# A change to a kernel

A Trainium2 kernel in raw Bass. Each change is traced through the code before it is run; then its result is given, and at the end why.

## The inputs

From the reference program:

~~~python
D_MODEL = 1024
BATCH = 1
SEQ = 256
DEPTH = 2
DEC_BATCH = 8
DEC_SEQ = 1
PAST_LEN = 2048
PAGE_SIZE = 128
D_POOL = D_MODEL // 2
N_POOL_GROUPS = 4
POOL_GROUP = D_POOL // N_POOL_GROUPS
POOL_WINDOWS = (2, 4, 8, 16)
POOL_BUF = max(POOL_WINDOWS) - 1
D_CONV = D_MODEL // 2
CONV_WIDTH = 31
CONV_BUF = CONV_WIDTH - 1
D_LRU = D_MODEL // 2
N_LRU_BLOCKS = 8
LRU_BLOCK = D_LRU // N_LRU_BLOCKS
LRU_CONV_WIDTH = 4
LRU_CONV_BUF = LRU_CONV_WIDTH - 1
LRU_C = 8.0
N_BRANCH = 3
IN_COLS = D_POOL + 2 * D_CONV + 2 * D_LRU + N_BRANCH * D_MODEL
D_FF = 2816
N_EXPERTS = 8
TOP_K = 2
D_EXPERT = 3584
N_DENSE = (DEPTH + 1) // 2
N_MOE = DEPTH // 2
ALPHA = (2.0 * DEPTH) ** 0.25
BETA = (8.0 * DEPTH) ** -0.25
LN_EPS = 1e-5
kernel_name = "hybrid_pool_conformer_rglru_decoder_step"
~~~

The reference program's inputs, by name, type and shape:

~~~text
x_prompt: float32 [1, 256, 1024]
x_sample: float32 [8, 1, 1024]
state_pool: float32 [2, 8, 15, 512]
state_conv: float32 [2, 8, 30, 512]
state_lru_conv: float32 [2, 8, 3, 512]
state_lru_h: float32 [2, 8, 512]
w_in: float32 [2, 1024, 5632]
b_gate: float32 [2, 3072]
w_pool: float32 [2, 4, 128, 128]
pool_scale: float32 [2, 512]
conv_w: float32 [2, 31, 512]
conv_b: float32 [2, 512]
conv_ln_g: float32 [2, 512]
conv_ln_b: float32 [2, 512]
lru_conv_w: float32 [2, 4, 512]
lru_conv_b: float32 [2, 512]
lru_wa: float32 [2, 8, 64, 64]
lru_ba: float32 [2, 512]
lru_wx: float32 [2, 8, 64, 64]
lru_bx: float32 [2, 512]
lru_lambda: float32 [2, 512]
w_br_pool: float32 [2, 512, 1024]
w_br_conv: float32 [2, 512, 1024]
w_br_lru: float32 [2, 512, 1024]
w_out: float32 [2, 1024, 1024]
ln1_g: float32 [2, 1024]
ln1_b: float32 [2, 1024]
ln2_g: float32 [2, 1024]
ln2_b: float32 [2, 1024]
ffn_w_gate: float32 [1, 1024, 2816]
ffn_w_up: float32 [1, 1024, 2816]
ffn_w_down: float32 [1, 2816, 1024]
moe_router: float32 [1, 1024, 8]
moe_w_gate: float32 [1, 8, 1024, 3584]
moe_w_up: float32 [1, 8, 1024, 3584]
moe_w_down: float32 [1, 8, 3584, 1024]
~~~

## The kernel

This version passes the check below. Parts that the changes do not touch are left out, as marked.

~~~python
from contextlib import ExitStack
import concourse.bass as bass
from concourse import mybir
P = 128
D = 1024
KT = D // P
TP, NS_ = 256, 8
T = TP + NS_
L = 2
C4 = 4
DB = C4 * P
CW, LW, PW = 31, 4, 16
# ... lines 13 to 21 left out
TAPS_AT = [(0, 0), (0, 2), (2, 3), (3, 8), (8, 13), (13, 17), (17, 18), (18, 18), (18, 22), (22, 27), (27, 31)] + [(0, 0)] * 5
AHEAD = 5
# ... lines 24 to 33 left out
C_ID, C_IO, C_TR, C_IC, C_IX, C_ALL = 0, P, P + CAP, 2 * P + CAP, 2 * P + CAP + 64, 2 * P + CAP + 72
# ... lines 35 to 130 left out
def trunk_kernel(nc, A, O):
    place, base = psum_plan()
    order = visit_order()
    with ExitStack() as ctx:
# ... lines 135 to 155 left out
        consts = sb("consts", [P, C_ALL])
        ident = consts[:, C_ID:C_ID + P]
        iota = consts[:, C_IO:C_IO + CAP]
        tri = consts[:, C_TR:C_TR + P]
        inv_cnt = consts[:, C_IC:C_IC + 64].rearrange("p (g w) -> p g w", g=4)
        idx_w = consts[:, C_IX:C_IX + NE]
        ones_d = sb("ones_d", [P, P])
# ... lines 163 to 172 left out
        warm = sb("warm", [P, 24])
# ... lines 174 to 548 left out
        def _(pe):
# ... lines 550 to 600 left out
            def stats(q, tiles):
# ... lines 602 to 604 left out
                for j in range(NSUM, KT):
                    end = j == KT - 1
                    read_out(pe, tiles[j])
                    if end:
                        pe.wait_ge(S["zadd"], (q + 1) * (NSUM - 1))
                        mm(bank(msq)[:, 0:T], ones_d[:, :], zsqsum, start=False, stop=False, skip_group_check=True)
                    t = mm(bank(mean)[:, 0:T], ones_d[:, :], z[:, j, :], start=(j == NSUM), stop=end,
# ... lines 612 to 615 left out
                    t = mm(bank(msq)[:, 0:T], ones_d[:, :], zsq[:, j, :], start=(j == NSUM), stop=end,
# ... lines 617 to 619 left out
                    if j == NSUM:
                        pe.wait_ge(S["zsum_ready"], (q + 1) * (NSUM - 1))
                        mm(bank(mean)[:, 0:T], ones_d[:, :], zsum, start=False, stop=False, skip_group_check=True)
# ... lines 623 to 639 left out
            for l in range(L):
                b0 = mixer_piece(l)
                for s, what in enumerate(IN_ORDER):
# ... lines 643 to 645 left out
                    for half in range(2):
                        n = b0 + 2 * s + half
# ... lines 648 to 763 left out
            for i in range(3):
                n = P if i < 2 else NS_
                for q in range(i):
                    mm(rk[0:n, i * NE:(i + 1) * NE], ones_d[:, 0:n], mask[:, q, :], start=(q == 0), stop=False)
                mm(rk[0:n, i * NE:(i + 1) * NE], tri[0:n, 0:n], mask[0:n, i, :], start=(i == 0), stop=True)
            for i in range(3):
                n = P if i < 2 else NS_
                t = mm(rk[:, 3 * NE:4 * NE], ones_d[0:n, :], mask[0:n, i, :], start=(i == 0), stop=(i == 2))
# ... lines 772 to 842 left out
                                t = mm3(ps[:, b, :], hh[:, c % 2, f * P:(f + 1) * P], hl[:, c % 2, f * P:(f + 1) * P],
                                        wh(slot, k, half * 512, half * 512 + 512, D),
                                        wl(slot, k, half * 512, half * 512 + 512, D),
                                        c == 0 and f == 0, c == NC - 1 and f == 3)
                            if c == NC - 1 and h:
                                t.then_inc(bank_full[b], 1)
                        if not (c == NC - 1 and h):
                            t.then_inc(S["part_used"], 1)
                gate_up(0)
                scatter(v, 0)
                gate_up(1, "g")
                scatter(v, 1)
                gate_up(1, "u")
                pe.wait_ge(*in_visit(bank_free, 7, v, 1))
                st = ps[:, 7, :].bitcast(F16)
                for i in range(3):
                    n = P if i < 2 else NS_
                    nc.tensor.transpose(st[:, i * P:i * P + n], onehot[0:n, i, :], ident16[0:n, 0:n])
                for i in range(3):
                    t = mm(ps[:, 7, 256:258], onehot[:, i, :], gsel[:, i, :], start=(i == 0), stop=(i == 2))
                t.then_inc(bank_full[7], 1)
                down(0)
                for c in range(2, NC):
                    gate_up(c)
                    if c < NC - 1:
                        down(c - 1)
                down(NC - 2)
                gather(v + 1, v)
                down(NC - 1)
            scatter(nv, 0)
            scatter(nv, 1)
            for j in range(KT):
                end = j == KT - 1
                pe.wait_ge(*in_visit(bank_free, 4 + j % 4, nv, j // 4))
                if j == 0:
                    pe.wait_ge(*in_visit(bank_free, 0, nv, -1))
                    pe.wait_ge(*in_visit(bank_free, 1, nv, -1))
                if j >= NSUM:
                    t = mm(ps[:, 0, 0:T], ones_d[:, :], z[:, j, :], start=(j == NSUM), stop=end,
                           skip_group_check=True)
                    if end:
                        t.then_inc(bank_full[0], 1)
                pe.wait_ge(S["zsq_ready"], 3 * KT + j + 1)
                t = mm(ps[:, 1, 0:T], ones_d[:, :], zsq[:, j, :], start=(j == 0), stop=end,
                       skip_group_check=True)
                if end:
                    t.then_inc(bank_full[1], 1)
                if j == NSUM:
                    pe.wait_ge(S["zsum_ready"], 4 * (NSUM - 1))
                    mm(ps[:, 0, 0:T], ones_d[:, :], zsum, start=False, stop=False, skip_group_check=True)
            for o, (h, i) in enumerate(OUT_ORDER):
                n = P if i < 2 else NS_
                b = 2 + o % 2
                pe.wait_ge(S["norm_ready"], KT + 4 * (h + 1))
                pe.wait_ge(*in_visit(bank_free, b, nv, o // 2 - 1))
                for k in range(4):
                    t = nc.tensor.transpose(ps[0:n, b, k * P:(k + 1) * P], x[:, 4 * h + k, i * P:i * P + n],
                                            ident)
                t.then_inc(bank_full[b], 1)
        @block.scalar
        def _(act):
            fn = nc.scalar.activation
            def hi(n):
                tiles, width = pre_piece(n)[1:]
                act.wait_ge(stage_full[n % SLOTS], 16 * (n // SLOTS + 1))
                if n >= SLOTS:
                    piece_done(act, n - SLOTS)
                fn(w_hi[:, n % SLOTS, 0:tiles * width], stage[:, n % SLOTS, 0:tiles * width], ACT.Copy,
                   scale=WS).then_inc(S["hi_done"], 1)
            def norm(q, mean, l, b):
                mean_full(act, mean)
                fn(stat[:, 0, :], mean_ap(mean), ACT.Square).then_inc(S["m2_ready"], 1)
                act.wait_ge(S["var_ready"], q + 1)
                fn(stat[:, 2, :], stat[:, 1, :], ACT.Sqrt).then_inc(S["std_ready"], 1)
                for j in range(KT):
                    act.wait_ge(S["nz_ready"], q * KT + j + 1)
                    if q < 2:
                        fn(xh[:, j, :], z[:, j, :], ACT.Identity, bias=vec_d(b, l, j)).then_inc(S["x_hi"], 1)
                    else:
                        fn(x[:, j, :], z[:, j, :], ACT.Identity, bias=vec_d(b, l, j)).then_inc(S["norm_ready"], 1)
# ... lines 923 to 929 stand in the diff
                else:
                    filled(eng, mean)
            def mean_ap(mean):
                return ps[:, mean[1], 0:T] if mean[0] == "tail" else bank(mean)[:, 0:T]
            act.dma_start(consts[:, :], A["consts"]).then_inc(S["ld_const"], 16)
            for k in range(KT):
                filled(act, ("xT", k))
                fn(xh[:, k, :], bank(("xT", k))[:, 0:T], ACT.Copy).then_inc(S["x_hi"], 1)
            for n in range(AHEAD):
                hi(n)
            def params():
                filled(act, "par512")
                fn(par[:, :, :], bank("par512")[:, 0:C4 * L * NR].rearrange("p (j r) -> p j r", j=C4),
                   ACT.Copy).then_inc(free_of("par512"), 1)
                filled(act, "par1024")
                fn(par_d[:, :, :], bank("par1024")[:, 0:KT * L * NQ].rearrange("p (j r) -> p j r", j=KT),
                   ACT.Copy).then_inc(free_of("par1024"), 1)
                read_out(act, "par512")
                read_out(act, "par1024")
            def states():
                for l_ in range(L):
                    for h in range(2):
                        n = ("st_conv", l_, h)
                        filled(act, n)
                        fn(win_s[:, l_, :, 4 * h:4 * h + 4, 0:CW - 1],
                           bank(n)[:, 0:C4 * 4 * (CW - 1)].rearrange("p (j b r) -> p j b r", j=C4, b=4),
                           ACT.Copy).then_inc(free_of(n), 1)
                    n = ("st_pool", l_)
                    filled(act, n)
                    fn(pool_s[:, l_, :, :, 0:PW - 1],
                       bank(n)[:, 0:C4 * NS_ * (PW - 1)].rearrange("p (j b r) -> p j b r", j=C4, b=NS_),
                       ACT.Copy).then_inc(free_of(n), 1)
                    n = ("st_lru", l_)
                    filled(act, n)
                    rows = bank(n)[:, 0:P].rearrange("p (j r) -> p j r", j=C4)
                    for j in range(C4):
                        fn(lru_s[:, l_, j, :, 0:LW - 1], rows[:, j, 0:24].rearrange("p (b r) -> p b r", b=NS_),
                           ACT.Copy)
                    fn(h0_s[:, l_, :, :], rows[:, :, 24:32], ACT.Copy).then_inc(free_of(n), 1)
# ... lines 969 to 976 stand in the diff
                    if s in (4, 5):
                        if l:
                            act.wait_ge(S["x_pool"], 2 * KT)
                        table(ACT.Sigmoid)
                        nm, w, out = ("ra", "lru_ba", rt) if s == 4 else ("ri", "lru_bx", ig)
                        for j in range(C4):
                            n = (nm, l, j)
                            filled(act, n)
                            fn(out[:, j, :], bank(n)[:, 0:T], ACT.Sigmoid, bias=vec(w, l, j)).then_inc(free_of(n), 1)
                    if s == 4:
                        table(ACT.Gelu_apprx_tanh)
                    if s == 6:
                        for j in range(C4):
                            n = ("pm", l, j)
                            filled(act, n)
                            fn(y_pool[:, j, :], bank(n)[:, 0:T], ACT.Copy, scale=vec("pool_scale", l, j))
                            fn(brh[:, j, :], bank(n)[:, 0:T], ACT.Copy, scale=vec("pool_scale", l, j)
                               ).then_inc(free_of(n), 1)
                    if s == 11:
                        act.wait_ge(S["conv_done"], (l + 1) * DT)
                        act.wait_ge(S["cp_ready"], (l + 1) * (C4 - DT))
                        act.wait_ge(S["cw_ready"], (l + 1) * C4)
                        fn(conv_sq, conv, ACT.Square).then_inc(S["csq_done"], 1)
                    for j in range(4):
                        name = ("mix", l, s, j)
                        o = bank(name)
                        if kind == "glu":
                            filled(act, name)
                            fn(sg[:, j, :], o[:, 0:T], ACT.Sigmoid, scale=1 / WS).then_inc(free_of(name), 1)
                        elif kind == "lru":
                            filled(act, name)
                            if j == 0:
                                act.wait_ge(S["zeroed"], l + 1)
                            fn(ulru[:, j, LW - 1:], o[:, 0:TP], ACT.Copy, scale=1 / WS)
                            fn(lru_s[:, l, j, :, LW - 1], o[:, TP:T], ACT.Copy, scale=1 / WS).then_inc(free_of(name), 1)
                        elif kind == "pool":
                            filled(act, name)
                            fn(upool[:, j, PW - 1:], o[:, 0:TP], ACT.Copy, scale=1 / WS)
                            fn(pool_s[:, l, j, :, PW - 1], o[:, TP:T], ACT.Copy, scale=1 / WS).then_inc(free_of(name), 1)
                        elif kind == "gelu":
                            filled(act, name)
                            fn(gelu[:, j, :], o[:, 0:T], ACT.Gelu_apprx_tanh, scale=1 / WS).then_inc(free_of(name), 1)
                        elif kind == "gate":
                            filled(act, name)
                            turn = {0: 0, 2: 1, 1: 2}[what[2]]
                            d = what[3] * 4 + j
                            if turn == 1:
                                read_out(act, ("mix", l, 7, d))
                            elif turn == 2:
                                act.wait_ge(S["merge_done"], l * KT + d + 1)
                            elif d == 0:
# ... lines 1028 to 1034 stand in the diff
                        act.wait_ge(S["sp_abs"], 1)
                        fn(spt[:, 1], spt[:, 0], ACT.Exp, scale=-1.0).then_inc(S["sp_exp"], 1)
                    if s == 5:
                        filled(act, ("ri", l, C4 - 1))
                        act.wait_ge(S["sp_done"], 1)
                        for j in range(C4):
                            read_out(act, ("ra", l, j))
                            fn(a_lru[:, j, :], rt[:, j, :], ACT.Exp, scale=sp8n[:, j, l:l + 1])
                            fn(rt[:, j, :], rt[:, j, :], ACT.Tanh, scale=sp4[:, j, l:l + 1]).then_inc(S["tanh_ready"], 1)
                    if s == 6:
                        act.wait_ge(S["tanh_ready"], (l + 1) * C4)
                        fn(rt, rt, ACT.Sqrt).then_inc(S["root_ready"], 1)
                    if s == 8:
                        act.wait_ge(S["hg_ready"], l + 1)
                        piece_done(act, b0 + 15)
                        for j in range(C4):
                            fn(brh[:, j, :], rq[:, j, :], ACT.Copy).then_inc(S["br_hi"], 1)
                    if s == 11:
                        filled(act, ("cmean", l))
                        fn(stat[:, 0, :], bank(("cmean", l))[:, 0:T], ACT.Square).then_inc(S["cm2_ready"], 1)
                        act.wait_ge(S["cvar_ready"], l + 1)
                        fn(stat[:, 2, :], stat[:, 1, :], ACT.Sqrt).then_inc(S["cstd_ready"], 1)
                        for j in range(C4):
                            act.wait_ge(S["cv_ready"], l * C4 + j + 1)
                            fn(conv_sq[:, j, :], conv[:, j, :], ACT.Silu, bias=vec("conv_ln_b", l, j),
                               scale=vec("conv_ln_g", l, j)).then_inc(S["silu_ready"], 1)
                        for j in range(C4):
                            act.wait_ge(S["silu_ready"], l * C4 + j + 1)
                            fn(brh[:, j, :], conv_sq[:, j, :], ACT.Copy).then_inc(S["br_hi"], 1)
                    if s == 13:
                        for d in range(KT):
                            act.wait_ge(S["mg_ready"], l * KT + d + 1)
                            fn(xh[:, d, :], merged[:, d, :], ACT.Copy).then_inc(S["mg_hi"], 1)
                        n = ("so", l)
                        filled(act, n)
                        if l:
                            act.wait_ge(S["out_dma"], 16 * (3 * L + 8 * l))
                        fn(so_out[0:81, :], bank(n)[0:81, :], ACT.Copy).then_inc(free_of(n), 1)
                    if kind == "out":
                        for j in range(4):
                            d = what[1] * 4 + j
                            read_out(act, ("mix", l, s, j))
                            fn(zsq[:, d, :], z[:, d, :], ACT.Square).then_inc(S["zsq_ready"], 1)
                norm(2 * l, ("mean", 2 * l), l, "ln1_b")
                if l == 0:
                    n = MIX
                    f = 0
                    for g, nf in enumerate(FG):
                        hi(n + AHEAD)
                        hi(n + 1 + AHEAD)
                        for j in range(nf):
                            filled(act, ("fg", g, j))
                            if g:
                                read_out(act, ("fu", g - 1, j))
                            fn(silu_d[:, j, :], bank(("fg", g, j))[:, 0:T], ACT.Silu,
                               scale=1 / WS).then_inc(free_of(("fg", g, j)), 1)
                        hi(n + 2 + AHEAD)
                        hi(n + 3 + AHEAD)
                        for j in range(nf):
                            read_out(act, ("fu", g, j))
                            fn(hdh[:, f + j, :], h_d[:, j, :], ACT.Copy).then_inc(S["f_hi"], 1)
                        n += 4
                        f += nf
                    for half in range(2):
                        for g in range(len(FG)):
                            hi(n + AHEAD)
                            n += 1
                        if half == 0:
                            table(ACT.Sqrt)
                        for j in range(4 * half, 4 * half + 4):
                            read_out(act, ("fd", j))
                            fn(zsq[:, j, :], z[:, j, :], ACT.Square).then_inc(S["zsq_ready"], 1)
                    norm(1, ("mean", 1), 0, "ln2_b")
            table(ACT.Sigmoid)
            filled(act, "logits_t")
            fn(logit_rows, bank("logits_t")[0:NE, 0:T], ACT.Copy).then_inc(free_of("logits_t"), 1)
            for i in range(3):
                n = P if i < 2 else NS_
                if i == 2:
                    act.wait_ge(S["gd_ready"], 1)
                    fn(route1[:, 4, :], route1[:, 3, :], ACT.Sigmoid)
                    fn(route1[:, 5, :], route1[:, 3, :], ACT.Sigmoid, scale=-1.0).then_inc(S["gs_ready"], 1)
# ... lines 1117 to 1143 left out
            with act.Fori(0, nv) as v:
# ... lines 1145 to 1149 left out
                for q, (kind, c, h) in enumerate(order):
                    if q + AHEAD < VISIT:
                        hi_v(q + AHEAD)
                    else:
                        with act.If(v < nv - 1):
                            hi_v(q + AHEAD)
# ... lines 1156 to 1169 left out
            table(ACT.Sqrt)
# ... lines 1171 to 1184 left out
        def _(dve):
# ... lines 1186 to 1245 left out
            V.memset(ones_d[:], 1.0 / D)
# ... lines 1247 to 1252 left out
            for n in range(AHEAD):
# ... lines 1254 to 1276 left out
            for l in range(L):
                b0 = mixer_piece(l)
                tap_at = [0] * C4
                def conv_taps(k0, k1):
                    for k in range(k0, k1):
                        for j in range(DT):
                            w = conv_tap(l, j, k)
                            src = glu[:, j, k:k + TP]
                            if k == 0:
                                i = V.tensor_scalar(conv[:, j, 0:TP], src, w, vec("conv_b", l, j), ALU.mult, ALU.add)
                            else:
                                own.after(tap_at[j])
                                i = V.scalar_tensor_tensor(conv[:, j, 0:TP], src, w, conv[:, j, 0:TP],
                                                           ALU.mult, ALU.add)
                            if k == CW - 1:
                                i.then_inc(S["conv_done"], 1)
                            else:
                                tap_at[j] = own.did(i)
                def merge(s, done, then=None):
                    for d in range(KT):
                        name = ("mix", l, s, d)
                        read_out(dve, ("mix", l, s - 2 + d // 4, d % 4))
                        filled(dve, name)
                        out = gates if done else merged
                        V.scalar_tensor_tensor(out[:, d, :], bank(name)[:, 0:T], 1 / WS, gates[:, d, :], ALU.mult,
                                               ALU.mult).then_inc(free_of(name), 1)
                        if done and d:
                            merge_sum(s, d - 1, done)
                        if then and d > 1:
                            then(d - 2)
                    if done:
                        merge_sum(s, KT - 1, done)
                    if then:
                        then(KT - 2)
                        then(KT - 1)
                def merge_sum(s, d, done):
                    read_out(dve, ("mix", l, s, d))
                    V.tensor_tensor(merged[:, d, :], merged[:, d, :], gates[:, d, :], ALU.add).then_inc(S[done], 1)
                def merged_lo(d):
                    dve.wait_ge(S["mg_hi"], l * KT + d + 1)
                    V.tensor_tensor(xl[:, d, :], merged[:, d, :], xh[:, d, :], ALU.subtract
                                    ).then_inc(S["mg_split"], 1)
                if l:
                    dve.wait_ge(S["packed"], 8 * l)
                V.memset(glu[:, :, 0:CW - 1], 0.0)
                for s, what in enumerate(IN_ORDER):
                    lo(b0 + 2 * s + AHEAD)
                    lo(b0 + 2 * s + 1 + AHEAD)
                    kind = what[0]
                    if kind == "val":
                        for j in range(4):
                            name = ("mix", l, s, j)
                            gl = ("mix", l, 0, j)
                            read_out(dve, gl)
                            filled(dve, name)
                            o = bank(name)
                            V.scalar_tensor_tensor(glu[:, j, CW - 1:], o[:, 0:TP], 1 / WS, sg[:, j, 0:TP], ALU.mult,
                                                   ALU.mult)
                            V.scalar_tensor_tensor(win_s[:, l, j, :, CW - 1], o[:, TP:T], 1 / WS, sg[:, j, TP:T],
                                                   ALU.mult, ALU.mult).then_inc(free_of(name), 1)
                        for j in range(4):
                            read_out(dve, ("mix", l, s, j))
                        filled(dve, ("st_lru", L - 1))
                        V.memset(upool[:, :, 0:PW - 1], 0.0)
                        V.memset(ulru[:, :, 0:LW - 1], 0.0).then_inc(S["zeroed"], 1)
                        if l == 0:
                            softplus()
                    if s == 2:
                        dve.wait_ge(S["zeroed"], l + 1)
                        for k in range(LW):
                            for j in range(C4):
                                src = ulru[:, j, k:k + TP]
                                if k == 0:
                                    read_out(dve, ("mix", l, s, j))
                                    i = V.tensor_scalar(xc[:, j, 0:TP], src, lru_tap(l, j, k), vec("lru_conv_b", l, j),
                                                        ALU.mult, ALU.add)
                                else:
                                    own.after(tap_at[j])
                                    i = V.scalar_tensor_tensor(xc[:, j, 0:TP], src, lru_tap(l, j, k),
                                                               xc[:, j, 0:TP], ALU.mult, ALU.add)
                                if k == LW - 1:
# ... lines 1358 to 1365 stand in the diff
                            V.tensor_tensor(brl[:, j, :], y_pool[:, j, :], brh[:, j, :],
                                            ALU.subtract).then_inc(S["br_ready"], 1)
                        dve.wait_ge(S["tanh_ready"], (l + 1) * C4)
                        dve.wait_ge(S["packed"], 8 * l + 4)
                        dve.wait_ge(S["xc_ready"], (l + 1) * C4)
                        dve.wait_ge(S["xw_ready"], (l + 1) * C4)
                        own.did(V.tensor_tensor(ig, ig, xc, ALU.mult))
                        dve.wait_ge(S["root_ready"], l + 1)
                        own.then(V.scalar_tensor_tensor(rq, a_lru, 1.0, rt, ALU.add, ALU.mult))
                        own.did(V.memset(a_lru[:, :, 0:1], 0.0))
                        own.then(V.memset(rq[:, :, 0:1], 1.0))
                        own.then(V.tensor_tensor(ig, ig, rq, ALU.mult))
                    if s == 7:
                        merge(s, None)
                        dve.wait_ge(S["packed"], 8 * l + 6)
                        for j in range(C4):
                            V.tensor_tensor_scan(hseq[:, j, 0:TP], a_lru[:, j, 0:TP], ig[:, j, 0:TP], 0.0, ALU.mult,
                                                 ALU.add)
                        own.then(V.tensor_tensor(a_lru[:, :, TP:T], a_lru[:, :, TP:T], h0_s[:, l, :, :], ALU.mult))
                        V.tensor_tensor(hseq[:, :, TP:T], a_lru[:, :, TP:T], ig[:, :, TP:T],
                                        ALU.add).then_inc(S["h_ready"], 1)
                        dve.wait_ge(S["h_ready"], l + 1)
                        for j in range(C4):
                            read_out(dve, ("mix", l, 4, j))
                        V.tensor_tensor(rq, hseq, gelu, ALU.mult).then_inc(S["hg_ready"], 1)
                    if s == 8:
                        for j in range(C4):
                            dve.wait_ge(S["br_hi"], 2 * l * C4 + j + 1)
                            V.tensor_tensor(brl[:, j, :], rq[:, j, :], brh[:, j, :],
# ... lines 1395 to 1400 stand in the diff
                        dve.wait_ge(S["cm2_ready"], l + 1)
                        mu = bank(("cmean", l))[:, 0:T]
                        V.tensor_tensor(stat[:, 1, :], bank(("csq", l))[:, 0:T], stat[:, 0, :],
                                        ALU.subtract).then_inc(free_of(("csq", l)), 1)
                        read_out(dve, ("csq", l))
                        V.tensor_scalar(stat[:, 1, :], stat[:, 1, :], 0.0, EPS, ALU.max, ALU.add
                                        ).then_inc(S["cvar_ready"], 1)
                        dve.wait_ge(S["conv_done"], (l + 1) * DT)
                        for j in range(C4):
                            t = V.tensor_tensor(conv[:, j, :], conv[:, j, :], mu, ALU.subtract)
                        t.then_inc(free_of(("cmean", l)), 1)
                        dve.wait_ge(S["cstd_ready"], l + 1)
                        read_out(dve, ("cmean", l))
                        own.then(V.reciprocal(stat[:, 0, :], stat[:, 2, :]))
                        for j in range(C4):
                            V.tensor_tensor(conv[:, j, :], conv[:, j, :], stat[:, 0, :],
                                            ALU.mult).then_inc(S["cv_ready"], 1)
                        for j in range(C4):
                            dve.wait_ge(S["br_hi"], (2 * l + 1) * C4 + j + 1)
                            V.tensor_tensor(brl[:, j, :], conv_sq[:, j, :], brh[:, j, :],
                                            ALU.subtract).then_inc(S["br_ready"], 1)
                    if s == 13:
                        merge(s, "mg_ready", merged_lo)
                    if kind == "out":
                        for j in range(4):
                            name = ("mix", l, s, j)
                            d = what[1] * 4 + j
                            filled(dve, name)
                            if l:
                                dve.wait_ge(S["x_pool"], KT + d + 1)
                            V.scalar_tensor_tensor(z[:, d, :], x[:, d, :], WS * ALPHA, bank(name)[:, 0:T], ALU.mult,
                                                   ALU.add).then_inc(free_of(name), 1)
                            add_up(2 * l, d, name)
                norm(2 * l, ("mean", 2 * l), ("msq", 2 * l), WS, l, "ln1_g", "ln1_b")
                if l == 0:
                    n = MIX
                    f = 0
                    for g, nf in enumerate(FG):
                        for i in range(4):
                            lo(n + i + AHEAD)
                        for j in range(nf):
                            fg, fu = ("fg", g, j), ("fu", g, j)
                            read_out(dve, fg)
                            if g:
                                dve.wait_ge(S["f_split"], f - 4 + j + 1)
                            filled(dve, fu)
                            V.scalar_tensor_tensor(h_d[:, j, :], bank(fu)[:, 0:T], 1 / WS, silu_d[:, j, :], ALU.mult,
                                                   ALU.mult).then_inc(free_of(fu), 1)
                        for j in range(nf):
                            dve.wait_ge(S["f_hi"], f + j + 1)
                            V.tensor_tensor(hdl[:, f + j, :], h_d[:, j, :], hdh[:, f + j, :],
                                            ALU.subtract).then_inc(S["f_split"], 1)
                        n += 4
                        f += nf
                    for half in range(2):
                        for g in range(len(FG)):
                            lo(n + AHEAD)
                            n += 1
                        for j in range(4 * half, 4 * half + 4):
                            name = ("fd", j)
                            filled(dve, name)
                            dve.wait_ge(S["x_pool"], j + 1)
                            V.scalar_tensor_tensor(z[:, j, :], x[:, j, :], WS * ALPHA, bank(name)[:, 0:T], ALU.mult,
                                                   ALU.add).then_inc(free_of(name), 1)
                            add_up(1, j, name)
                    norm(1, ("mean", 1), ("msq", 1), WS, 0, "ln2_g", "ln2_b")
            V.memset(gsel[:, :, :], 0.0).then_inc(S["e_split"], 1)
            lg = route[:, 1]
            own.then(V.memset(lg, 0.0))
            own.did(V.memset(rank[:, :, :], -1.0))
            dve.wait_ge(S["norm_ready"], KT)
            for j in range(KT):
                n = own.did(V.tensor_scalar(z[:, j, :], x[:, j, :], WS * ALPHA, None, ALU.mult))
            filled(dve, "logits")
            own.did(V.tensor_copy(lg[:, 0:2, :], bank("logits")[:, 0:2 * NE].rearrange("p (i e) -> p i e", i=2)))
            V.tensor_copy(lg[0:NS_, 2, :], bank("logits")[0:NS_, 2 * NE:3 * NE]).then_inc(free_of("logits"), 1)
            read_out(dve, "logits")
            big = [P, 3, NE]
            def largest(src, sel, m):
                own.then(V.tensor_reduce(m, src, X, ALU.max))
# ... lines 1481 to 1559 left out
            with dve.Fori(0, nv) as v:
# ... lines 1561 to 1565 left out
                for q in range(VISIT):
                    if q + AHEAD < VISIT:
                        lo_v(q + AHEAD)
                    else:
                        with dve.If(v < nv - 1):
                            lo_v(q + AHEAD)
# ... lines 1572 to 1622 left out
def kernel(**inputs):
# ... lines 1624 to 1628 left out
    for name in _INS:
        arrays[f"in_{name}"] = np.ascontiguousarray(inputs[name])
        ins[name] = nc.dram_tensor(f"in_{name}", arrays[f"in_{name}"].shape, F32, kind="ExternalInput").ap()
    arrays["in_consts"] = constants()
    ins["consts"] = nc.dram_tensor("in_consts", (P, C_ALL), F32, kind="ExternalInput").ap()
# ... lines 1634 to 1638 left out
~~~

## The check

Each version is built for the chip and then run in the instruction-level simulator with its race detector on. The run must end, and the outputs must be finite and agree with the reference within bounds. A version can fail by a data race, a semaphore race, a deadlock, NaN or inf, wrong values, a read of memory that it has not written, or a refusal by the build. The simulator fills memory that was never written with NaN and refuses most reads of bytes that still belong to an earlier tile.

## Change 1, to the kernel above

~~~diff
--- before.py
+++ after.py
@@ -923,7 +923,7 @@
             tables = [0]
             def table(func):
                 tables[0] += 1
-                fn(warm[:, tables[0] - 1:tables[0]], ones_d[:, 0:1], func)
+                fn(warm[:, tables[0] - 1:tables[0]], consts[:, 0:1], func)
             def mean_full(eng, mean):
                 if mean[0] == "tail":
                     eng.wait_ge(*in_visit(bank_full, 0, mean[2], 0))
@@ -969,8 +969,12 @@
             for l in range(L):
                 b0 = mixer_piece(l)
                 for s, what in enumerate(IN_ORDER):
+                    start = l == 0 and s == 0
+                    if start:
+                        table(ACT.Sigmoid)
                     hi(b0 + 2 * s + AHEAD)
-                    hi(b0 + 2 * s + 1 + AHEAD)
+                    if not start:
+                        hi(b0 + 2 * s + 1 + AHEAD)
                     kind = what[0]
                     if s == 14:
                         table(ACT.Sqrt)
@@ -1028,7 +1032,8 @@
                                 act.wait_ge(S["pooled_ready"], (l + 1) * C4)
                             fn(gates[:, d, :], o[:, 0:T], ACT.Sigmoid, bias=gate_bias(l, what[2], d),
                                scale=1 / WS).then_inc(free_of(name), 1)
-                    if l == 0 and s == 0:
+                    if start:
+                        hi(b0 + 1 + AHEAD)
                         params()
                     if l == 0 and s == 1:
                         states()
@@ -1358,8 +1363,8 @@
                                     i.then_inc(S["xc_ready"], 1)
                                 else:
                                     tap_at[j] = own.did(i)
-                    for k in range(*TAPS_AT[s]):
-                        conv_taps(k, k + 1)
+                    if s < 10:
+                        conv_taps(*TAPS_AT[s])
                     if s == 6:
                         for j in range(C4):
                             read_out(dve, ("pm", l, j))
@@ -1395,6 +1400,7 @@
                                             ALU.subtract).then_inc(S["br_ready"], 1)
                     if s == 10:
                         merge(s, "merge_done")
+                        conv_taps(*TAPS_AT[s])
                     if s == 11:
                         filled(dve, ("cmean", l))
                         filled(dve, ("csq", l))
~~~

### Trace

1. The diff, hunk by hunk.
 - `table()` on ScalarE takes its input from `consts[:, 0:1]` instead of `ones_d[:, 0:1]`. It writes one column of `warm`, which is `[P, 24]`.
 - The head of ScalarE's mixer loop gets `start = l == 0 and s == 0`, one more `table(ACT.Sigmoid)`, and at `start` only one of the two `hi` calls. This touches `w_hi`, `stage` and `S["hi_done"]`.
 - The tail of that step issues `hi(b0 + 1 + AHEAD)` before `params()`.
 - VectorE's tap loop becomes `conv_taps(*TAPS_AT[s])` for s < 10. It touches `conv`, `glu`, `tap_at`, `own` and `S["conv_done"]`.
 - At s = 10, VectorE runs `merge` first and then the taps.

2. The new read of `consts`. Who writes column 0, and is the write before the first `table`? The writer is `act.dma_start(consts[:, :], A["consts"]).then_inc(S["ld_const"], 16)`, issued on ScalarE's own queue. Issue there orders nothing: the Trainium skill's DMA page states that only the full 16 on the semaphore means the data has landed. No ScalarE wait on `ld_const` is printed. The first `table` now stands at l = 0, s = 0, behind eight times `filled(act, ("xT", k))`. Those banks are filled by TensorE transposes of x. A transpose takes an identity, and the fp32 one is `ident = consts[:, C_ID:C_ID + P]` with C_ID = 0, whose first column is exactly `consts[:, 0:1]`. TensorE must have waited for `ld_const` before reading it, and the chain DMA, TensorE wait, transpose, bank full, ScalarE wait orders the read. TensorE's line for xT is left out, but the identity it needs is in this tensor. The step closes on the `filled(act, ("xT", k))` line.

3. Would `ones_d` have been ordered that early? It is written by `V.memset(ones_d[:], 1.0 / D)` on VectorE, and ScalarE at s = 0 has no printed wait that implies that memset. The switch of source removes that question. The later `table` calls stand behind the same xT waits in ScalarE's program order, and no printed line writes `consts` again.

4. Values and legality. Column 0 of the identity is 1 on partition 0 and 0 elsewhere. The printed functions are Sigmoid, Gelu and Sqrt, all finite at 0 and 1. An `ACT.Ln` would give -inf at 0, but no printed call has it. The operand is a `[P, 1]` SBUF read, the same shape as before. `warm` is read by no printed line.

5. Columns of `warm`. The printed calls per layer are s = 4 Sigmoid, s = 4 Gelu, s = 5 Sigmoid and s = 14 Sqrt, so 8 over two layers. One Sqrt in the dense part, one Sigmoid before the router and one Sqrt after the visits make 11. The new one makes 12 of 24. Left-out ScalarE lines may add some; the room is 12 more columns.

6. `hi` order. The prelude runs n = 0..4. With b0 = 0 for layer 0, step s = 0 issues `hi(5)`, then the four `sg` activations, then `hi(6)`. Step s = 1 issues `hi(7)`, `hi(8)`; a middle step s = 7 issues `hi(19)`, `hi(20)`. For l = 1, s = 0, `start` is false and both are issued at the head. Every n is issued once and in rising order, so `hi_done` still counts pieces: after `hi(6)` it stands at 7. One engine with a strict FIFO does all these increments, so no semaphore race arises.

7. Can the delayed `hi(6)` close a cycle? VectorE's s = 0 runs `lo(5)`, `lo(6)`; a low part needs the high part, so `lo(6)` now stalls until `sg` is done. `sg` needs `filled(act, ("mix", 0, 0, j))`. TensorE for s = 0 takes pieces `n = b0 + 2 * s + half` = 0 and 1. Their high parts are from the prelude, and their low parts from VectorE's `for n in range(AHEAD)` before the layer loop. VectorE has no other work at s = 0: `TAPS_AT[0]` is (0, 0), and the kind is glu, since the val step reads `("mix", l, 0, j)`. So nothing that TensorE needs for s = 0 lies behind `lo(6)`. Piece 6 is first used at s = 3, half 0.

8. Slot safety of `hi(6)`. It waits `stage_full[n % SLOTS]` and, if n >= SLOTS, `piece_done(act, n - SLOTS)`. Both waits travel with the call, and a later issue only makes them easier to meet. The freed PSUM bank of `sg` comes earlier than before. `params()` still follows `hi(6)` and the `sg` work, as it did. Sigmoid, Copy, Sigmoid on ScalarE need no new data dependency: the new `table` writes only its own `warm` column. This closes.

9. Taps for s < 10. The old loop called `conv_taps(k, k + 1)` for k in order; the new call runs `for k in range(k0, k1)` outside `for j in range(DT)`, the same order. At s = 3 this is k = 3..7, at s = 9 it is 22..26. Empty pairs do nothing. For s >= 11 every entry is (0, 0), so the guard drops nothing there.

10. Taps at s = 10. The pair is (27, 31): k = 27, 28, 29, 30, and k = 30 = CW - 1 increments `conv_done`, DT times per layer as before. `own.after(tap_at[j])` for k = 27 waits on the count kept from k = 26. `merge` contains no `own` call, so the sequence of `own.did` counts is unchanged. `merge` touches `gates`, `merged` and PSUM banks, not `conv` or `glu`, so no hazard between the two blocks.

11. Does `merge(10)` depend on those taps through another engine? `merge` waits `read_out(dve, ("mix", l, 8 or 9, ...))`, freed by ScalarE's gates at s = 8 and 9, and `filled` of `("mix", l, 10, d)`. ScalarE's wait for `conv_done` is at s = 11, behind those gates. TensorE's s = 10 product reads the branch prepared at s = 8 (`br_hi`, `br_ready`), whose VectorE and ScalarE lines precede s = 10. The conv branch becomes `brh` only at s = 11, for the merge at 13.

12. Could TensorE place the `cmean` and `csq` matmuls before its s = 10 product? Then it would wait for `csq_done`, ScalarE for `conv_done`, VectorE for the product: a cycle. TensorE's place for them is left out. The readers, `filled(act, ("cmean", l))` and `filled(dve, ("cmean", l))`, both stand in s = 11, and ScalarE squares `conv` only at the head of s = 11. No printed line puts the statistics ahead of s = 10, so this stays a residual doubt and not a finding.

13. After s = 10: ScalarE at s = 11 waits `conv_done`, squares, then its third-turn gates wait `merge_done >= l * KT + d + 1`. VectorE reaches both without needing s = 11. `lo(b0 + 27)` at s = 11 followed both blocks before and still does. VectorE's s = 11 reads `cmean` after ScalarE's square; no cycle. The last layer repeats with counts `2 * DT` and 16.

14. Weighing. No certain fault appears. The riskiest new access is the early read of `consts[:, 0:1]`, closed by `filled(act, ("xT", k))`, whose transposes need the identity in that tensor. Behind it stands the unseen place of TensorE's `cmean` matmuls. The forecast is a pass.

Verdict before the run: it passes the check (chance of passing: 88 in 100).

### Result

The version passed the check.

## Why change 1 passed

A near version failed with a data race:

~~~text
RaceCondition: Single-core race (core 0)
READ(ones_d) without proper synchronization with prior op WRITE(ones_d) which is DVE instruction #1, but this READ is only synchronized with DVE instructions through #0.
Prior Instruction I-10332 : DVE Memset out=[dt.float32@ones_d_set:[[128, 128], [1, 128]]] mode=Const constant=981467136 
Current Instruction I-8971 : ACT Activation out=[dt.float32@warm_set:[[24, 128], [1, 1]]] in=[dt.float32@ones_d_set:[[128, 128], [1, 1]], 0, 1, 0] func=ActivationFunctionType.Sigmoid 
~~~

From that version to this one:

~~~diff
--- before.py
+++ after.py
@@ -924,5 +924,5 @@
             def table(func):
                 tables[0] += 1
-                fn(warm[:, tables[0] - 1:tables[0]], ones_d[:, 0:1], func)
+                fn(warm[:, tables[0] - 1:tables[0]], consts[:, 0:1], func)
             def mean_full(eng, mean):
                 if mean[0] == "tail":
~~~

The riskiest place is the new `table(ACT.Sigmoid)` under `if start:`. It is now ScalarE's first `table` call, ahead of any wait on a product that needs VectorE's work.

The near version kept `ones_d[:, 0:1]` as input there. Its message names the pair: the ScalarE Sigmoid I-8971, writing `warm` and reading `ones_d`, and the VectorE Memset I-10332, which is DVE instruction #1. The read was synchronized only through #0. The printed writer is `V.memset(ones_d[:], 1.0 / D)`; the constant 981467136 is the bit pattern of 1/1024. The rule comes from the message: a read must be synchronized with the prior write.

In the passing kernel the first call stood at l = 0, s = 4, after waits such as `filled(act, name)` in the glu step, whose products likely need VectorE's low parts. Those later VectorE results put the read behind the memset.

This version reads `consts[:, 0:1]`, written by ScalarE's own DMA with `S["ld_const"]`. Its order likely comes from `filled(act, ("xT", k))`: the xT transposes need `ident`, which starts at column 0 of `consts`, so TensorE must have waited for the load. TensorE's lines are left out.

The other edits keep order: `hi(6)` still precedes its first use at s = 3, and the taps still run from 0 to 30. A simulator pass settles nothing about the chip.

The trace in hindsight. The forecast was right. Steps 2 and 3 decided it: step 3 saw that nothing printed at s = 0 orders `ones_d` for ScalarE, which the near version's message confirms, and step 2 ordered `consts` through the xT banks. The recounts hold: 12 printed `table` calls against 24 columns of `warm`, `hi_done` at 7 after `hi(6)`, taps 27 to 30 at s = 10.

Steps that rest on left-out lines include step 2 (TensorE's xT transposes and its wait on the load), step 7 (the body of `lo` and the prelude) and step 11 (which branch TensorE reads at s = 10). Step 12's doubt about the place of the `cmean` matmuls is settled for the simulator by the pass: no deadlock occurred.

To carry over. When a dummy activation that only warms a table is moved earlier, check who writes its input and whether the engine has already waited, directly or through another engine, on that write. An input whose load earlier waits already cover can be safe where a constant set on VectorE is not.
